# A change to a kernel

A Trainium2 kernel in raw Bass. Each change is traced through the code before it is run; then its result is given, and at the end why.

## The inputs

From the reference program:

~~~python
D_MODEL = 1024
BATCH = 1
SEQ = 256
DEPTH = 2
CTX_LEN = 256
GRID_W = 64
EPS = 1e-6
ADA_CHUNKS = 9
D_FF = 2816
FFN_RESIDUAL_WEIGHT = 0.5
D_MIX = D_MODEL
MLA_HEADS = 8
NOPE_DIM = 64
ROPE_DIM = 32
AXIS_DIM = ROPE_DIM // 2
QK_HEAD_DIM = NOPE_DIM + ROPE_DIM
V_HEAD_DIM = 64
Q_LORA = 384
KV_LORA = 256
ATT_WIDTH = MLA_HEADS * V_HEAD_DIM
ROPE_BASE = 10000.0
Q_BLOCK = 128
SG_GROUPS = 4
SG_GROUP_DIM = 64
SG_WIDTH = SG_GROUPS * SG_GROUP_DIM
CHUNK = 128
CONV_WIDTH = 256
CONV_K = 3
OFF_KV = Q_LORA
OFF_KPE = OFF_KV + KV_LORA
OFF_SG = OFF_KPE + ROPE_DIM
OFF_CONV = OFF_SG + 2 * SG_WIDTH
MIX_IN_DIM = OFF_CONV + 3 * CONV_WIDTH
HEAD_DIM = 64
D_MIX_2 = D_MODEL
D_MLSTM = D_MIX_2 // 2
D_NA = D_MIX_2 - D_MLSTM
H_MLSTM = D_MLSTM // HEAD_DIM
H_NA = D_NA // HEAD_DIM
N_GATE = 4 * H_MLSTM
D_IN = 4 * D_MLSTM + 3 * D_NA + N_GATE
MLSTM_CHUNK = 64
NA_ROWS_MAX = 8
NA_COLS = 16
D_FF_2 = 4 * D_MODEL
N_MOD = 6
F_BIAS_LO = 3.0
F_BIAS_HI = 6.0
_drawn_inputs = setup_inputs
def setup_inputs(seed=0):
    out = dict(first_inputs(seed))
    for name, value in second_inputs(seed + 1).items():
        if name != "x":
            out[name + "_2"] = value
    return out
def setup_inputs(seed=0):
    import zlib
    import numpy as np
    out = dict(_drawn_inputs(seed))
    spreads = {}
    factors = {'g_ffn1': 8.0,
     'g_mix': 5.236,
     'g_q_lat': 8.0,
     'g_kv_lat': 6.754,
     'g_q_head': 8.0,
     'g_k_head': 8.0,
     'g_sgu': 55.233,
     'b_spatial': 50.897,
     'g_out': 5.562,
     'g_ffn2': 8.0,
     'norm1_g_2': 6.916,
     'mlstm_norm_g_2': 64.0,
     'rpb_2': 50.088,
     'norm2_g_2': 4.84,
     'final_g_2': 8.116}
    for name, (base, spread) in spreads.items():
        noise = np.random.default_rng([zlib.crc32(name.encode()), seed]).standard_normal(out[name].shape)
        drawn = base * np.exp(spread * noise) if base else spread * noise
        out[name] = jnp.asarray(drawn.astype(out[name].dtype))
    for name, factor in factors.items():
        out[name] = (out[name] * factor).astype(out[name].dtype)
    return out
~~~

## The kernel

This version passes the check below. Parts that the changes do not touch are left out, as marked.

~~~python
from collections import namedtuple
from contextlib import ExitStack
import numpy as np
import concourse.bass as bass
from concourse import mybir
P = 128
D = 1024
DC = D // P
LAT, CTX = 256, 256
TOK = LAT + CTX
HALVES = ((0, LAT, 0), (LAT, TOK, 1))
EPS = 1e-6
GRID_W = 64
D_FF = 2816
PAIRS = D_FF // P
Q_LORA, KV_LORA, ROPE = 384, 256, 32
NOPE, QK, VD = 64, 96, 64
HEADS = 8
SG = 256
CONV = 256
QC, KC = Q_LORA // P, KV_LORA // P
# ... lines 22 to 24 left out
MC = D_MLP // P
HD = 64
HP = 4
CREDIT = 1
RING = 8
UNIT = 1024
# ... lines 31 to 33 left out
ATTN_BANK = 1
# ... lines 35 to 40 left out
ADA_BANKS = (5, 6)
FED_BANK = 7
FED_UP, FED_DOWN, FED_RING = 5, 2, 4
U_SWIGLU, U_DOWN = 2 * PAIRS, PAIRS
MIX_FM = QC + KC + 1 + 6 + 2
U_MIX = MIX_FM + 2
# ... lines 47 to 52 stand in the diff
SPAN = (slice(0, TOK), slice(0, TOK), slice(LAT, TOK), slice(LAT, TOK))
# ... lines 54 to 60 left out
    at, off = {}, 0
    def put(key, width):
        nonlocal off
        at[key] = (off, width)
# ... lines 65 to 79 left out
for _name, _w in (("ident", P), ("ones", P), ("rot1", P), ("cos1", LAT), ("sin1", LAT),
                  ("rot2", P), ("cos2", LAT), ("sin2", LAT), ("ada_sel", 8),
                  ("fed_sel", 8)):
    CONSTS[_name] = (_off, _w)
# ... lines 84 to 90 stand in the diff
                             "shifted", "which", "n", "src", "glu_end", "ada"), defaults=(None,) * 12 + (0,))
class NormSpec:
    pass
def make_plan():
# ... lines 95 to 99 left out
    def phase(kind, **more):
        adds = more.pop("adds")
        ph = Phase(kind=kind, at=Counts(**count), **more)
        for key, n in adds.items():
            count[key] += n
        plan.append(ph)
        return ph
    def norm(what, chunks, tokens, pieces, shifted, layer):
        n = chunks * pieces
        wide = ({"norm2": "mlp"}.get(what, what), layer) in SEVEN
        ada = plan[-1].ada if plan[-1].kind == "down7" else 0
        return phase("norm", what=what, chunks=chunks, tokens=tokens, pieces=pieces, shifted=shifted, layer=layer,
                     ada=ada, adds=dict(ada=ada, fed=ada, sq=chunks, sum=1, std=1, rstd=1, scaled=4 if wide else n, nout=n if shifted else 0))
    def swiglu(layer, which, tokens, ada):
        halves = tokens // LAT
        norm(which, DC, tokens, halves, True, layer)
        if (which, layer) in SEVEN:
# ... lines 117 to 127 left out
    for l in range(2):
        tokens = TOK if l == 0 else LAT
        halves = tokens // LAT
        tiles = tokens // P
        swiglu(l, "ffn1", TOK, 0 if l else FED_UP)
        norm("mix", DC, TOK, 2, True, l)
        phase("mix_in", layer=l, tokens=tokens, tiles=tiles,
              adds=dict(unit=U_MIX + 1, acc=MIX_FM + tiles, evac=MIX_FM + tiles))
        norm("q_lat", QC, tokens, 1, False, l)
        norm("kv_lat", KC, TOK, 1, False, l)
        phase("values", layer=l, tokens=tokens, adds=dict(values=4))
        phase("gating", layer=l, tokens=tokens, tiles=tiles, adds=dict(sg=1))
        norm("sg", 2, tokens, 1, False, l)
# ... lines 141 to 150 stand in the diff
        halves, tiles = tokens // LAT, tokens // P
        norm("norm1", DC, TOK, 2, True, l)
        phase("gates", layer=l, adds=dict(unit=1 + 2 * 4, gates=1))
        phase("pairs", layer=l, tokens=tokens, tiles=tiles, adds=dict(pair=HP, pairtile=2 * HP * tiles))
        phase("mix2", layer=l, which="mix2", tokens=tokens, n=U_OUT, adds=dict(unit=U_OUT, out=4, h=DC * halves))
        norm("norm2", DC, tokens, halves, True, l)
        if ("mlp", l) in SEVEN:
            phase("up7", layer=l, which="mlp", tokens=tokens, n=MC // 2,
                  adds=dict(unit=MC, glu=MC // 2, prep=MC // 2, comb=4, fold=MC // 2))
# ... lines 160 to 167 left out
PLAN, TOTAL = make_plan()
FED = [ph.at.ada - 1 + b for ph in PLAN if ph.kind in ("up7", "norm") for b in range(ph.ada)]
def build(nc, stream, fed_w, head_w, pair_m, pair_n, na_bias, sg_w, masks, consts, params, xT, ctxT, ctx2T, outT):
    units = TOTAL["unit"]
    with ExitStack() as ctx:
        def sb(name, shape):
            return ctx.enter_context(nc.sbuf_tensor(name, shape, F32))
        def sem(name):
            return ctx.enter_context(nc.semaphore(name))
        h = sb("h", [P, DC, TOK])
        xn = sb("xn", [P, DC, TOK])
        ring = sb("ring", [P, RING, UNIT])
# ... lines 180 to 186 left out
        eps = sb("eps", [P, 1])
        root_table = sb("root_table", [1, 1])
        sa = sb("sa", [P, 2, TOK])
        std = sb("std", [P, P])
        rstd = sb("rstd", [P, 3, P])
# ... lines 192 to 194 left out
        mix = sb("mix", [P, 6720])
        mix_at = [0]
        def carve(*shape):
            n = int(np.prod(shape))
            part = mix[:, mix_at[0]:mix_at[0] + n]
            mix_at[0] += n
            if len(shape) == 1:
                return part
            names = "abcd"[:len(shape)]
            return part.rearrange(f"p ({' '.join(names)}) -> p {' '.join(names)}",
                                  **{k: v for k, v in zip(names[1:], shape[1:])})
# ... lines 206 to 210 left out
        probs = sb("probs", [P, 2, TOK])
        probsT = sb("probsT", [P, 2, TOK])
        nmax = sb("nmax", [P, 4])
        rsum = sb("rsum", [P, 4])
        rinv = sb("rinv", [P, 4])
# ... lines 216 to 222 stand in the diff
        mix_at[0] = 0
        tri = carve(2, P)
        nabias = carve(2, 2, LAT)
# ... lines 226 to 232 left out
        PS = ctx.enter_context(nc.psum_tensor("PS", [P, 8, 512], F32))
        qlat, kvlat = arena[:, 0:3, :], arena[:, 3:5, :]
        cv = arena[:, 5:11, :]
        sgu = arena[:, 11:13, :]
        merged = arena[:, 13:21, :]
# ... lines 238 to 240 left out
        hval = arena[:, 25:29, :]
        hqk = arena[:, 29:31, :]
# ... lines 243 to 249 stand in the diff
        g_a = arena[0:64, 8, :]
# ... lines 251 to 268 left out
        ident, ones = const("ident"), const("ones")
        weights_in = [sem(f"weights_in{s}") for s in range(RING)]
        weights_used = sem("weights_used")
        params_in = sem("params_in")
        x_in = sem("x_in")
# ... lines 274 to 281 left out
        ada_done = sem("ada_done")
# ... lines 283 to 287 left out
        glu_done = sem("glu_done")
        out_ready = sem("out_ready")
        h_ready = sem("h_ready")
        norm_sq = sem("norm_sq")
        norm_sum = sem("norm_sum")
        norm_std = sem("norm_std")
        norm_rstd = sem("norm_rstd")
        norm_spread = sem("norm_spread")
        norm_scaled = sem("norm_scaled")
# ... lines 297 to 315 left out
        head_rotated = sem("head_rotated")
# ... lines 317 to 319 left out
        head_rope = sem("head_rope")
        score_ready = sem("score_ready")
        max_ready = sem("max_ready")
        exp_done = sem("exp_done")
        probs_turned = sem("probs_turned")
# ... lines 325 to 332 stand in the diff
        seven_comb = sem("seven_comb")
# ... lines 334 to 413 left out
        def beside(ph):
            i = PLAN.index(ph)
            return PLAN[i + 1:i + 8]
# ... lines 417 to 426 stand in the diff
        def unit_at(ph, j):
# ... lines 428 to 459 left out
        def out_bank(m):
            return (m + 4) % 8
# ... lines 462 to 467 left out
        def h_wait(eng, ph, c):
            if ph.at.h == 0:
                eng.wait_ge(x_in, 32)
            else:
                last = last_down(ph)
                eng.wait_ge(h_ready, last.at.h + (c + 1) * (last.tokens // LAT))
# ... lines 474 to 484 stand in the diff
            with sp.Fori(1, whole) as i:
                for s in range(RING):
                    sp.wait_ge(weights_used, i * RING + (s - RING + 2))
                    sp.dma_start(ring[:, s, :], stream[bass.ds(i * RING + s, 1)].rearrange("o p n -> p (o n)"))\
                        .then_inc(weights_in[s], 16)
            for u in range(whole * RING, units):
                sp.wait_ge(weights_used, u - RING + 2)
# ... lines 492 to 554 left out
        def _(pe):
            def unit_in(u0, j, i=0, rounds=1):
                u = u0 + j
                pe.wait_ge(weights_in[u % RING], i * (16 * rounds) + 16 * (u // RING + 1))
                return u % RING
# ... lines 560 to 591 left out
            def ada_turn(ph, block, i=0):
                banks = ADA_BANKS
                pe.wait_ge(ada_done, i + (ph.at.ada + block))
                pe.wait_ge(ada_row, i + (ph.at.ada + block + 1))
                for c in range(4):
                    m = pe.matmul(PS[:, banks[1], 8 * c:8 * c + 8], adarow[:, c * P:(c + 1) * P], const("ada_sel"),
# ... lines 598 to 611 stand in the diff
                if ph.ada:
                    pe.wait_ge(h_ready, ph.at.h)
                    fed_sum(ph, 0, 5, ph.at.ada)
                for n, q in enumerate(in_a_row(ph)):
                    pe.wait_ge(norm_rstd, q.at.rstd + 1)
# ... lines 617 to 630 stand in the diff
            def spread(src, bank, tokens):
                rows = tokens // 4
# ... lines 633 to 764 left out
            def mix2(ph):
# ... lines 766 to 769 left out
                for k in LATE_ROWS:
                    for m_ in range(DC):
                        m = mix2_row(ph, k, m_)
                        if k == 3:
                            if m_ in (0, 2, 4):
                                m.then_inc(weights_used, 1)
                        elif m_ % 2:
                            m.then_inc(out_ready, 1)
# ... lines 778 to 797 stand in the diff
                        m = pe.matmul(PS[:, out_bank(m_), 0:ph.tokens], ring[:, s, m_ * P:(m_ + 1) * P], rhs,
                                      start=isinstance(i, int) and k == 0, stop=True, skip_group_check=True)
                        if m_ == 0:
                            m.then_inc(weights_used, 1)
                        if m_ % 2:
                            m.then_inc(out_ready, 1)
# ... lines 804 to 871 left out
            def project(ph, p, j):
                if j == 0:
                    pe.wait_ge(headw_in, p * 16 + 16 * (ph.at.head + 1))
                src, n, o, cols = ((qlat, QC, 0, ph.tokens), (kvlat, KC, QC, TOK))[j]
                for k in range(n):
                    m = pe.matmul(PS[:, j, 0:cols], headw[:, (o + k) * P:(o + k + 1) * P], src[:, k, 0:cols],
                                  start=k == 0, stop=k == n - 1)
                m.then_inc(head_qk, 1)
# ... lines 880 to 897 left out
            def heads_before(ph):
                tiles, H0, T0 = ph.tiles, ph.at.head, ph.at.headtile
                def rotate(j, sem_):
                    pe.matmul(PS[:, 7 - j, 0:LAT], const("rot1"), qkraw[:, j, 0:LAT], start=True, stop=True)\
# ... lines 902 to 909 stand in the diff
                        for t in range(4 if j else tiles):
                            m = pe.matmul(PS[32 * t:32 * t + 32, j, 0:P], ones[:, 0:32],
                                          qkt[:, j, t * P:(t + 1) * P], start=True, stop=True)
                        m.then_inc(head_ss, 1)
                def spread_roots(p):
                    pe.wait_ge(head_rstd, p * 2 + (2 * H0 + 2))
                    for j in range(2):
                        m = spread(hrstd[:, j, :], j, TOK if j else ph.tokens)
                    m.then_inc(head_spread, 1)
                return rotate, sums, spread_roots
            def heads(ph):
                tiles, H0, T0 = ph.tiles, ph.at.head, ph.at.headtile
                rotate, sums, spread_roots = heads_before(ph)
                def scores(i, t):
                    keys = 0 if t < 2 else LAT
                    if t >= 2:
                        pe.wait_ge(exp_done, i * tiles + (T0 + t - 1))
# ... lines 927 to 993 stand in the diff
                    xn_in(ph, k)
                    m = pe.matmul(PS[:, 0, :], ring[:, s, k * P:(k + 1) * P], xn[:, k, :],
                                  start=k == 0, stop=k == DC - 1)
                    if k == 0:
                        m.then_inc(weights_used, 1)
                m.then_inc(gate_mm, 1)
                pe.wait_ge(ada_done, ph.at.ada)
# ... lines 1001 to 1055 left out
                def scores(i, t):
                    cols = SPAN[t]
                    for e in range(2):
                        r = slice(64 * e, 64 * e + 64)
                        keys = keys5[r, P:P + TOK] if t == 0 else keys5[r, cols]
                        pe.matmul(PS[:, pm_bank(2 * t + e), cols], qkraw[r, 0, t * P:(t + 1) * P], keys,
                                  start=True, stop=True).then_inc(pm_score, 1)
# ... lines 1063 to 1069 left out
                def turned(i, n, made, copied, turned_):
                    pe.wait_ge(made, i * per + (N0 + n + 1))
                    if n >= 1:
                        pe.wait_ge(copied, i * per + (N0 + n))
                    for k in range(4 - len(KEYS[n // 2]), 4):
                        m = pe.transpose(PS[:, 0, k * P:(k + 1) * P], probs[:, n % 2, k * P:(k + 1) * P], ident)
                    m.then_inc(turned_, 1)
# ... lines 1077 to 1125 left out
                    def beside(spot):
                        if not last:
                            mlstm_products(ph, i + 1, 3 * DC * spot // spots, 3 * DC * (spot + 1) // spots)
                            return
                        for k, m_ in rows[len(rows) * spot // spots:len(rows) * (spot + 1) // spots]:
                            m = mix2_row(after, k, m_)
                            if (k, m_) == rows[0]:
                                m.then_inc(weights_used, 1)
# ... lines 1134 to 1157 left out
            def mlp(ph):
                def eight(i, first):
                    for j in range(RING):
                        pe.wait_ge(relu_read, i * RING + (ph.at.silu + j - 3))
                        fm_unit(unit_in(ph.at.unit, j, i), j % 4, ph.tokens, ph if first and j == 0 else None)
                eight(0, True)
                with pe.Fori(1, MC // RING) as i:
                    eight(i, False)
            pe.wait_ge(setup_done, 1)
# ... lines 1167 to 1173 stand in the diff
        @block.scalar
        def _(act):
            chain = [0]
            def link(ins):
                chain[0] += 1
                ins.then_inc(act_chain, 1)
# ... lines 1180 to 1187 stand in the diff
                           ACT.Silu).then_inc(cond_ready, 1)
            def ada_copy(ph, block, i=0, bank=ADA_BANKS[0], row=0):
                act.wait_ge(ada_mm, i + (ph.at.ada + block))
                act.activation(adarow2[:, row, :], PS[:, bank, :], ACT.Copy).then_inc(ada_row, 1)
            def norm_copy(ph, c):
# ... lines 1193 to 1198 stand in the diff
                act.activation(squares(ph)[:, c, 0:ph.tokens], norm_spec(ph).src[:, c, 0:ph.tokens], ACT.Square)\
                    .then_inc(norm_sq, 1)
            def std_of(ph):
                s = norm_spec(ph)
                act.wait_ge(norm_sum, ph.at.sum + 1)
                if ph.at.rstd:
                    act.wait_ge(norm_rstd, ph.at.rstd)
# ... lines 1206 to 1212 stand in the diff
                link(act.activation(root_table[:, :], eps[0:1, :], ACT.Sqrt))
                if s.src is h and s.bank == 2 and last_down(ph).which == "mlp":
                    act.wait_ge(h_ready, ph.at.h)
                for c in range(ph.chunks):
                    if s.src is h:
# ... lines 1218 to 1223 stand in the diff
                            if cnd == 0:
                                norm_copy(ph, c)
                            act.wait_ge(norm_scaled, ph.at.scaled + 2 * cnd + c // 4 + 1)
# ... lines 1227 to 1352 left out
            def heads(ph):
                tiles, T0 = ph.tiles, ph.at.headtile
                raw, roots = heads_before(ph)
                def exps(i, t):
                    k = 0 if t < 2 else LAT
                    act.wait_ge(max_ready, i * tiles + (T0 + t + 1))
                    act.activation(probs[:, t % 2, k:TOK], PS[:, 2 + t % 2, k:TOK], ACT.Exp,
                                   bias=nmax[:, t:t + 1], accum_out=rsum[:, t:t + 1]).then_inc(exp_done, 1)
                def turned(i, t):
                    k = 0 if t < 2 else LAT
                    act.wait_ge(probs_turned, i * tiles + (T0 + t + 1))
# ... lines 1364 to 1369 stand in the diff
                        raw(i + 1)
                    turned(i, 0)
                    if not last:
                        roots(i + 1)
                    if tiles > 2:
# ... lines 1375 to 1395 stand in the diff
                o, _ = COLS[("b_gate", ph.layer)]
# ... lines 1397 to 1403 left out
            def pairs(ph):
# ... lines 1405 to 1516 left out
                weigh(0, 1)
# ... lines 1518 to 1525 stand in the diff
        @block.vector
        def _(dve):
            chain = [0, None, 0]
            def link(ins):
                chain[0] += 1
                ins.then_inc(dve_chain, 1)
                if chain[1] is None:
                    dve.wait_ge(dve_chain, chain[0])
                else:
                    dve.wait_ge(dve_chain, chain[1] * chain[2] + chain[0])
            def loop(i, per):
                chain[1], chain[2] = i, per
                return chain[0]
            def loop_end(start, times):
                assert chain[0] - start == chain[2], (chain[0] - start, chain[2])
                chain[0] = start + chain[2] * times
                chain[1] = None
# ... lines 1543 to 1555 left out
            def ada_add(ph, block, i=0, bank=ADA_BANKS[1]):
                ob, _ = COLS["b_ada"]
                first = ph.at.ada - 1 + block
                out = mod[:, bass.ds(i * 32 + 32 * first, 32)]
                bias = par[:, bass.ds(i * DC + (ob + DC * first), DC)]
                dve.wait_ge(ada_turned, i + (first + 1))
                tt(out.rearrange("p (h c j) -> p h c j", h=2, c=4),
                   PS[:, bank, 0:32].rearrange("p (c h j) -> p h c j", c=4, h=2),
# ... lines 1564 to 1569 stand in the diff
                s = norm_spec(ph)
                if ph.shifted:
                    dve.wait_ge(ada_done, s.blocks + 1)
                    if ph.at.scaled:
                        dve.wait_ge(norm_scaled, ph.at.scaled)
                    if ph.at.nout:
# ... lines 1576 to 1581 stand in the diff
                while PLAN[PLAN.index(ph) - 1 - place].kind == "norm":
                    place += 1
                dve.reciprocal(rstd[0:rows, place, :], std[0:rows, :]).then_inc(norm_rstd, 1)
                if before_seven(ph):
                    dve.wait_ge(norm_spread, ph.at.rstd + 1)
# ... lines 1587 to 1875 left out
            def heads_before(ph):
# ... lines 1877 to 1890 left out
                def normed(p):
# ... lines 1892 to 1894 left out
                    else:
                        tt(hqk[:, 0, 0:LAT], qkraw[:, 0, 0:LAT], PS[:, 0, 0:LAT], ALU.mult)
                        ins = tt(hqk[:, 1, :], qkraw[:, 1, :], PS[:, 1, :], ALU.mult)
                    ins.then_inc(head_rope, 1)
                return rope, roots, normed
            def heads(ph):
                tiles, T0 = ph.tiles, ph.at.headtile
                rope, roots, normed = heads_before(ph)
                def maxes(i, t):
                    k = 0 if t < 2 else LAT
# ... lines 1905 to 1938 stand in the diff
                dve.wait_ge(gate_mm, G + 1)
# ... lines 1940 to 2051 left out
            def mlp(ph):
                with dve.Fori(0, MC // RING) as i:
                    for j in range(RING):
                        dve.wait_ge(relu_read, i * RING + (ph.at.silu + j + 1))
# ... lines 2056 to 2068 stand in the diff
    return w.reshape(DC, P, m, P).transpose(2, 1, 0, 3).reshape(m, P, UNIT)
def unit_tm(w):
    n = w.shape[1]
    return w.reshape(DC * n // UNIT, UNIT // n, P, n).transpose(0, 2, 1, 3).reshape(-1, P, UNIT)
def unit_rows(w):
    return w.reshape(-1, P, UNIT)
def unit_seven(w):
    pairs = w.shape[0] // (2 * P)
# ... lines 2077 to 2090 left out
    axis = ROPE // 2
# ... lines 2092 to 2136 left out
def layout(x, c, ctx, c_ctx, w_ada, b_ada, g_ffn1, w_ffn1_in, w_ffn1_out, g_mix, w_mix_in, g_q_lat, w_q_up, g_kv_lat,
# ... lines 2138 to 2141 left out
    ada = np.concatenate([unit_ada(w_ada[0]), unit_ada(w_ada[1]), unit_ada(w_ada_2[0]), unit_ada(w_ada_2[1])])
# ... lines 2143 to 2152 left out
        pair_m.append(np.concatenate([fm[j] for j in (q_, k_, o_)], axis=2))
        pair_n.append(np.concatenate([fm[j] for j in (nq, nk)], axis=2))
        gate_units += [unit_tm(np.ascontiguousarray(w[v_])), unit_tm(np.ascontiguousarray(w[nv]))]
        na_bias.append(neighbour_bias(rpb_2[l]))
    parts = []
    for ph in PLAN:
# ... lines 2159 to 2164 left out
        if ph.kind == "up7":
            w = unit_fm(w_mlp1_2[l - 2] if ph.which == "mlp" else
                        interleaved((w_ffn1_in if ph.which == "ffn1" else w_ffn2_in)[l]))
            parts.append(w)
# ... lines 2169 to 2176 stand in the diff
            parts += [unit_fm(q), unit_fm(kv), unit_fm(padded(kpe, NOPE, P)),
# ... lines 2178 to 2197 left out
        np.repeat(b_spatial[l], 64, axis=0).reshape(2, P, P).transpose(1, 0, 2).reshape(P, 2 * P)], axis=1)
# ... lines 2199 to 2217 left out
    return dict(pair_m=np.concatenate(pair_m), pair_n=np.concatenate(pair_n), na_bias=np.concatenate(na_bias),
                masks=scan_masks(), stream=stream, fed_w=ada[FED].reshape(-1, P, UNIT), head_w=head_w.reshape(2 * HEADS, P, HW), sg_w=sg_w, consts=consts,
                params=params,
                xT=np.ascontiguousarray(x[0].T), ctxT=np.ascontiguousarray(ctx[0].T),
                ctx2T=np.ascontiguousarray(ctx_2[0].T))
# ... lines 2223 to 2232 left out
~~~

## The check

Each version is built for the chip and then run in the instruction-level simulator with its race detector on. The run must end, and the outputs must be finite and agree with the reference within bounds. A version can fail by a data race, a semaphore race, a deadlock, NaN or inf, wrong values, a read of memory that it has not written, or a refusal by the build. The simulator fills memory that was never written with NaN and refuses most reads of bytes that still belong to an earlier tile. The race detector takes semaphore waits and drains, with what follows from them, as order. Queue order serves between TensorE's matmuls and transposes, except in the row-tile case below; on another engine it does not order a compute instruction's write after an earlier compute instruction's read, whatever the distance. It also counts as data races, when nothing orders them, two engines on one PSUM bank and 32-partition quadrant, reads included; two matmuls from different row tiles of one tiling mode into one bank and quadrant; and two Pool instructions in which different Q7 cores both read or both write the same 16 partitions, the cores being counted from each operand's start partition. A wait on an engine's compute instruction covers its earlier compute instructions. Most reads of SBUF or PSUM bytes last written under another tensor's name are refused, padding included.

## Change 1, to the kernel above

~~~diff
--- before.py
+++ after.py
@@ -47,6 +47,8 @@
 FM_BEFORE, FM_BESIDE = QC + KC + 1, 8
 CV_ORDER = ((1, 0), (2, 0), (0, 0), (1, 1), (2, 1), (0, 1))
 U_OUT = DC
+MIX_FIRST = DC // 2
+FREE_TILES, THEN_TILES, ENDED_TILES, NORM_TILE = (4, 1, 2), (6, 7), (0, 3), 5
 EARLY_ROWS, LATE_ROWS = (0, 1, 2, 4, 5, 6), (3, 7)
 EARLY_TILES, NEXT_TILES, LAST_TILES = (6, 7), (2, 3, 4), (0, 5, 1)
 KEYS = ((1, 2, 3, 0), (0, 1, 2, 3), (2, 3), (2, 3))
@@ -84,7 +86,7 @@
     _off += _w
 N_CONSTS = _off
 COUNTED = ("unit", "acc", "evac", "silu", "glu", "out", "h", "sq", "sum", "std", "rstd", "scaled", "nout", "ada",
-           "sg", "head", "headtile", "merge", "gates", "pair", "pairtile", "values",
+           "sg", "head", "headtile", "gates", "pair", "pairtile", "values",
            "fed", "prep", "comb", "fold", "folding", "step")
 Counts = namedtuple("Counts", COUNTED)
 Phase = namedtuple("Phase", ("kind", "at", "layer", "what", "tokens", "tiles", "blocks", "chunks", "pieces",
@@ -141,10 +143,8 @@
         norm("cv", 2, tokens, 1, False, l)
         phase("heads", layer=l, tokens=tokens, tiles=tiles, ada=HEADS - 1,
               adds=dict(unit=(HEADS - 1) * DC, ada=HEADS - 1, head=HEADS, headtile=HEADS * tiles))
-        phase("turn", layer=l, tokens=tokens, tiles=tiles, adds=dict(merge=4))
         norm("attn", 4, tokens, 1, False, l)
-        phase("down", layer=l, which="mix", tokens=tokens, n=U_OUT, src="merged", glu_end=0,
-              adds=dict(unit=U_OUT, out=4 * U_OUT, h=DC * halves))
+        phase("mix1", layer=l, which="mix", tokens=tokens, n=U_OUT, adds=dict(unit=U_OUT, out=4, h=DC * halves))
         swiglu(l, "ffn2", tokens, 0 if l else FED_UP)
     for l in range(2, 4):
         tokens = TOK if l == 2 else LAT
@@ -216,7 +216,7 @@
         gqs = sb("gqs", [P, 1])
         small = sb("small", [P, 64])
         headw = carve(HW)
-        attn_tok = carve(4, HEADS * VD)
+        fed_store = carve(4, HEADS * VD)
         vpad = carve(4, 4, P)
         sgw = carve(6 * P)
         zc = carve(2, 2, LAT + 2)
@@ -243,7 +243,7 @@
         hroots = arena[:, 31, :].rearrange("p (r j n) -> p r j n", r=2, j=2)
         hstd, hrstd = hroots[:, 0], hroots[:, 1]
         hidden = arena
-        fed_sums = ([attn_tok[:, 2 * j:2 * j + 2, :].rearrange("p a n -> p (a n)") for j in range(2)],
+        fed_sums = ([fed_store[:, 2 * j:2 * j + 2, :].rearrange("p a n -> p (a n)") for j in range(2)],
                     [fed_more[:, :], arena[:, 22:24, :].rearrange("p a n -> p (a n)")])
         fed_ring = [arena[:, 24 + 2 * r:26 + 2 * r, :].rearrange("p a n -> p (a n)") for r in range(FED_RING)]
         merged2 = arena[:, 0:8, :]
@@ -325,8 +325,7 @@
         probsT_ready = sem("probsT_ready")
         pv_ready = sem("pv_ready")
         attn_done = sem("attn_done")
-        attn_turned = sem("attn_turned")
-        merge_ready = sem("merge_ready")
+        probs_scaled = sem("probs_scaled")
         out_done = sem("out_done")
         relu_read = silu_done
         seven_prep = sem("seven_prep")
@@ -417,10 +416,10 @@
         def made_beside(ph):
             return ph.kind in ("values", "gating") or ph.kind == "norm" and ph.what in ("q_lat", "kv_lat", "sg", "cv")
         def squares(ph):
-            at = {"q_lat": 25, "kv_lat": 28, "sg": 21, "cv": 23}.get(ph.what, 24)
+            at = {"q_lat": 25, "kv_lat": 28, "sg": 21, "cv": 23, "attn": 5}.get(ph.what, 24)
             return arena[:, at:at + ph.chunks, :]
         def norm_bank(ph):
-            before = [q for q in PLAN[:PLAN.index(ph)] if q.kind in ("down", "down7", "mix2")]
+            before = [q for q in PLAN[:PLAN.index(ph)] if q.kind in ("down", "down7", "mix1", "mix2")]
             return 2 if before and before[-1].kind == "down7" else out_bank(0)
         def before_seven(ph):
             return PLAN.index(ph) + 1 < len(PLAN) and PLAN[PLAN.index(ph) + 1].kind == "up7"
@@ -474,11 +473,13 @@
                 if ph.layer == 2:
                     eng.wait_ge(ctx2_in, 16)
         def last_down(ph):
-            return [q for q in PLAN[:PLAN.index(ph)] if q.kind in ("down", "down7", "mix2")][-1]
+            return [q for q in PLAN[:PLAN.index(ph)] if q.kind in ("down", "down7", "mix1", "mix2")][-1]
         gate_sums = nc.dram_tensor("gate_sums", (64, TOK), F32, kind="Internal").ap()
         block = ctx.enter_context(nc.Block())
         @block.sync
         def _(sp):
+            for at, src in ((0, xT), (LAT, ctxT)):
+                sp.dma_start(h[:, :, at:at + LAT], src.rearrange("(c p) t -> p c t", p=P)).then_inc(x_in, 16)
             for u in range(RING):
                 sp.dma_start(ring[:, u, :], stream[u]).then_inc(weights_in[u], 16)
             whole = units // RING
@@ -598,14 +599,20 @@
                                   start=True, stop=True)
                 m.then_inc(ada_turned, 1)
             def ada(ph):
+                first = PLAN[1]
+                norm_sums(first)
+                norm_roots(first, 0)
                 with pe.Fori(0, ph.blocks) as i:
                     for k in range(0, DC, 2):
                         ada_units(ph, 0, k, k, i)
                     ada_turn(ph, 0, i)
             def norm(ph):
                 s = norm_spec(ph)
-                if ph.at.std:
-                    pe.wait_ge(norm_std, ph.at.std)
+                if ph == PLAN[1]:
+                    return
+                if ph.what == "attn":
+                    return attn_norm(ph)
+                pe.wait_ge(norm_std, ph.at.std)
                 if s.bank == 2 and s.src is h:
                     pe.wait_ge(seven_folded, last_down(ph).at.fold + 3)
                 norm_sums(ph)
@@ -617,14 +624,15 @@
                     spread(rstd[:, n, :], norm_spec(q).bank, q.tokens).then_inc(norm_spread, 1)
                 if ph.ada:
                     fed_sum(ph, 1, 7, ph.at.ada)
-            def norm_sums(ph):
+            def norm_sums(ph, chunks=None):
                 s = norm_spec(ph)
-                for c in range(ph.chunks):
+                for c in chunks or range(ph.chunks):
                     pe.wait_ge(norm_sq, ph.at.sq + c + 1)
                     for t in range(ph.tokens // P):
                         m = pe.matmul(PS[32 * t:32 * t + 32, s.bank, 0:P], ones[:, 0:32],
                                       squares(ph)[:, c, t * P:(t + 1) * P], start=c == 0, stop=c == ph.chunks - 1)
-                m.then_inc(norm_sum, 1)
+                if c == ph.chunks - 1:
+                    m.then_inc(norm_sum, 1)
             def norm_roots(ph, place):
                 pe.wait_ge(norm_rstd, ph.at.rstd + 1)
                 spread(rstd[:, place, :], norm_spec(ph).bank, ph.tokens).then_inc(norm_spread, 1)
@@ -778,20 +786,15 @@
                         else:
                             m.then_inc(weights_used, 1)
             def down(ph):
-                src = hidden if ph.src == "hidden" else merged if ph.layer < 2 else merged2
+                src = hidden
                 head = ph.n % RING or RING
                 def rows(i, k):
                     s = unit_in(ph.at.unit, k, i)
-                    if ph.src == "hidden":
-                        pe.wait_ge(glu_done, i * RING + (ph.glu_end - ph.n + k + 1))
-                    if ph.src == "merged" and ph.layer < 2:
-                        pe.wait_ge(norm_scaled, ph.at.scaled - 4 + min(k, 3) + 1)
+                    pe.wait_ge(glu_done, i * RING + (ph.glu_end - ph.n + k + 1))
                     for m_ in range(DC):
-                        if ph.src == "merged" and ph.layer < 2 and k == 0 and out_bank(m_) == ATTN_BANK:
-                            pe.wait_ge(norm_scaled, ph.at.scaled)
-                        if ph.src == "hidden" and isinstance(i, int) and k == 0 and m_ == 1:
+                        if isinstance(i, int) and k == 0 and m_ == 1:
                             pe.wait_ge(ada_done, ph.at.ada)
-                        if ph.src == "hidden" and isinstance(i, int) and k == 0 and m_ == 4:
+                        if isinstance(i, int) and k == 0 and m_ == 4:
                             pe.wait_ge(glu_done, ph.glu_end)
                         rhs = src[:, k, 0:ph.tokens] if isinstance(i, int) else \
                             src[:, bass.ds(i * RING + k, 1), 0:ph.tokens].rearrange("p o n -> p (o n)")
@@ -902,8 +905,8 @@
                         .then_inc(sem_, 1)
                 def sums(p):
                     pe.wait_ge(head_raw, p * 2 + (2 * H0 + 1))
-                    if not isinstance(p, int):
-                        pe.wait_ge(attn_done, p * tiles + (T0 - tiles + CREDIT))
+                    if p:
+                        pe.wait_ge(attn_done, p - 1 + (H0 + CREDIT))
                     rotate(0, head_rot)
                     for j in range(2):
                         pe.wait_ge(head_sq, p * 2 + (2 * H0 + j + 1))
@@ -927,67 +930,126 @@
                     pe.matmul(PS[:, 2 + t % 2, keys:TOK], hqk[:, 0, t * P:(t + 1) * P], hqk[:, 1, keys:TOK],
                               start=True, stop=True).then_inc(score_ready, 1)
                 def turned(i, t):
-                    pe.wait_ge(exp_done, i * tiles + (T0 + t + 1))
+                    pe.wait_ge(probs_scaled, i * tiles + (T0 + t + 1))
                     for k in range(0 if t < 2 else 2, 4):
                         m = pe.transpose(PS[:, 4, k * P:(k + 1) * P], probs[:, t % 2, k * P:(k + 1) * P],
                                          ident)
                     m.then_inc(probs_turned, 1)
-                def values(i, t, last):
-                    k0 = 0 if t < 2 else 2
-                    pe.wait_ge(probsT_ready, i * tiles + (T0 + t + 1))
-                    pe.wait_ge(attn_done, i * tiles + (T0 + t + CREDIT))
-                    if t == 0 and not last:
-                        pe.wait_ge(head_rotated, i + (H0 + 2))
+                def values(i, pair, last):
+                    k0 = 2 * pair
+                    pe.wait_ge(probsT_ready, i * tiles + (T0 + 2 * pair + 2))
+                    if pair == 0:
+                        pe.wait_ge(attn_done, i + (H0 + CREDIT))
+                        if not last:
+                            pe.wait_ge(head_rotated, i + (H0 + 2))
                     for k in range(k0, 4):
-                        m = pe.matmul(PS[:, 7, 0:VD], probsT[:, t % 2, k * P:(k + 1) * P],
-                                      hval[:, k, bass.ds(i * VD, VD)], start=k == k0, stop=k == 3)
+                        for e in range(2):
+                            m = pe.matmul(PS[64 * e:64 * e + 64, 7, pair * P:(pair + 1) * P],
+                                          hval[:, k, i * VD:(i + 1) * VD], probsT[:, e, k * P:(k + 1) * P],
+                                          start=k == k0, stop=k == 3)
                     m.then_inc(pv_ready, 1)
-                def iteration(i, last):
-                    fill = (lambda k: None) if last else (lambda k: ada_units(ph, 0, k, k, i))
+                def iteration(i):
+                    fill = lambda k: ada_units(ph, 0, k, k, i)
                     pe.wait_ge(head_rope, i + (H0 + 1))
                     scores(i, 0)
                     scores(i, 1)
-                    if not last:
-                        project(ph, i + 1, 0)
-                        project(ph, i + 1, 1)
+                    project(ph, i + 1, 0)
+                    project(ph, i + 1, 1)
                     if tiles == 2:
                         fill(0)
                     turned(i, 0)
-                    if not last:
-                        sums(i + 1)
+                    sums(i + 1)
                     fill(0 if tiles > 2 else 2)
-                    values(i, 0, last)
                     if tiles > 2:
                         scores(i, 2)
                         turned(i, 1)
                         scores(i, 3)
                         fill(2)
-                        values(i, 1, last)
+                        values(i, 0, False)
                         fill(4)
                         turned(i, 2)
+                        fill(6)
+                        turned(i, 3)
+                        spread_roots(i + 1)
                     else:
+                        turned(i, 1)
                         fill(4)
-                        turned(i, 1)
-                    fill(6)
-                    if not last:
+                        values(i, 0, False)
+                        fill(6)
                         spread_roots(i + 1)
+                    ada_turn(ph, 0, i)
                     if tiles > 2:
-                        values(i, 2, last)
+                        values(i, 1, False)
+                def last_iteration(i):
+                    attn, out = (PLAN[PLAN.index(ph) + e] for e in (1, 2))
+                    rows = [(k, m_) for m_ in FREE_TILES for k in range(MIX_FIRST, DC)]
+                    spots = 2 * tiles
+                    def beside(spot):
+                        for k, m_ in rows[len(rows) * spot // spots:len(rows) * (spot + 1) // spots]:
+                            m = mix1_row(out, k, m_)
+                            if (k, m_) == rows[0]:
+                                m.then_inc(weights_used, 1)
+                    pe.wait_ge(head_rope, i + (H0 + 1))
+                    scores(i, 0)
+                    scores(i, 1)
+                    pe.wait_ge(norm_scaled, attn.at.scaled)
+                    pe.wait_ge(ada_done, out.at.ada)
+                    norm_sums(attn, range(3))
+                    beside(0)
+                    beside(1)
+                    turned(i, 0)
+                    beside(2)
+                    if tiles > 2:
+                        scores(i, 2)
+                    turned(i, 1)
+                    if tiles > 2:
+                        scores(i, 3)
+                    beside(3)
+                    values(i, 0, True)
+                    if tiles > 2:
+                        beside(4)
+                        turned(i, 2)
+                        beside(5)
+                        beside(6)
                         turned(i, 3)
-                        if not last:
-                            ada_turn(ph, 0, i)
-                    values(i, tiles - 1, last)
-                    if tiles == 2 and not last:
-                        ada_turn(ph, 0, i)
-                with pe.Fori(0, HEADS - 1) as i:
-                    iteration(i, False)
-                iteration(HEADS - 1, True)
-            def turn(ph):
-                pe.wait_ge(attn_done, ph.at.headtile + CREDIT)
-                for c in range(4):
-                    for t in range(ph.tiles):
-                        m = pe.transpose(PS[:, c, t * P:(t + 1) * P], attn_tok[:, t, c * P:(c + 1) * P], ident)
-                    m.then_inc(attn_turned, 1)
+                        beside(7)
+                        values(i, 1, True)
+                for i in range(HEADS - 1):
+                    iteration(i)
+                last_iteration(HEADS - 1)
+            def mix1_row(ph, k, m_):
+                return pe.matmul(PS[:, out_bank(m_), 0:ph.tokens],
+                                 ring[:, unit_in(ph.at.unit, (k - MIX_FIRST) % DC), m_ * P:(m_ + 1) * P],
+                                 merged[:, k, 0:ph.tokens], start=k == MIX_FIRST, stop=True, skip_group_check=True)
+            def attn_norm(ph):
+                out = PLAN[PLAN.index(ph) + 1]
+                first = range(MIX_FIRST, DC)
+                for m_ in THEN_TILES:
+                    for k in first:
+                        mix1_row(out, k, m_)
+                norm_sums(ph, (3,))
+                for m_ in ENDED_TILES:
+                    for k in first:
+                        mix1_row(out, k, m_)
+                norm_roots(ph, 0)
+            def mix1(ph):
+                tiles = [m_ for m_ in range(DC) if m_ != NORM_TILE]
+                for k in range(2):
+                    pe.wait_ge(norm_scaled, ph.at.scaled - 4 + k + 1)
+                    for m_ in tiles:
+                        mix1_row(ph, k, m_)
+                pe.wait_ge(norm_scaled, ph.at.scaled)
+                for k in (*range(MIX_FIRST, DC), 0, 1):
+                    m = mix1_row(ph, k, NORM_TILE)
+                    if k != MIX_FIRST:
+                        m.then_inc(weights_used, 1)
+                for k in range(2, 4):
+                    for m_ in range(DC):
+                        m = mix1_row(ph, k, m_)
+                        if m_ == 0:
+                            m.then_inc(weights_used, 1)
+                        if k == 3 and m_ % 2:
+                            m.then_inc(out_ready, 1)
             def gates(ph):
                 s = unit_in(ph.at.unit, 0)
                 for k in range(DC):
@@ -1167,7 +1229,7 @@
             pe.wait_ge(params_in, 32)
             pe.wait_ge(cond_ready, 1)
             run = dict(ada=ada, norm=norm, swiglu=swiglu, down=down, mix_in=mix_in, heads=heads,
-                       turn=turn, gates=gates, pairs=pairs, mlp=mlp, up7=up7, down7=down7, mix2=mix2)
+                       mix1=mix1, gates=gates, pairs=pairs, mlp=mlp, up7=up7, down7=down7, mix2=mix2)
             for ph in PLAN:
                 if not made_beside(ph):
                     run[ph.kind](ph)
@@ -1180,8 +1242,6 @@
                 act.wait_ge(act_chain, chain[0])
             act.dma_start(cst[:, :], consts).then_inc(params_in, 16)
             act.dma_start(par[:, :], params).then_inc(params_in, 16)
-            act.dma_start(h[:, :, 0:LAT], xT.rearrange("(c p) t -> p c t", p=P)).then_inc(x_in, 16)
-            act.dma_start(h[:, :, LAT:TOK], ctxT.rearrange("(c p) t -> p c t", p=P)).then_inc(x_in, 16)
             act.wait_ge(params_in, 32)
             act.wait_ge(setup_done, 1)
             act.activation(cond[:, :, 0:4], col("cond", None, 0, 4 * DC).rearrange("p (c j) -> p c j", j=4),
@@ -1193,6 +1253,7 @@
                 if ph.ada and c in (1, 3):
                     ada_copy(ph, c // 2, bank=(5, 7)[c // 2], row=c // 2)
             def ada(ph):
+                stats(PLAN[1])
                 with act.Fori(0, ph.blocks) as i:
                     ada_copy(ph, 0, i)
             def square(ph, c):
@@ -1206,7 +1267,7 @@
                 rows = ph.tokens // 4
                 act.activation(std[0:rows, :], PS[0:rows, s.bank, 0:P], ACT.Sqrt, bias=eps[0:rows, :],
                                scale=1.0 / s.dim).then_inc(norm_std, 1)
-            def norm(ph):
+            def stats(ph):
                 s = norm_spec(ph)
                 if ph.at.sum:
                     act.wait_ge(norm_sum, ph.at.sum)
@@ -1218,6 +1279,15 @@
                         h_wait(act, ph, c)
                     square(ph, c)
                 std_of(ph)
+            def norm(ph):
+                s = norm_spec(ph)
+                if ph.what == "attn":
+                    act.wait_ge(attn_done, ph.at.head + CREDIT)
+                    square(ph, 3)
+                    std_of(ph)
+                    return
+                if ph != PLAN[1]:
+                    stats(ph)
                 if before_seven(ph):
                     for a, b, cnd in s.pieces:
                         for c in range(ph.chunks):
@@ -1364,6 +1434,7 @@
                     act.activation(probsT[:, t % 2, k:TOK], PS[:, 4, k:TOK], ACT.Copy)\
                         .then_inc(probsT_ready, 1)
                 def iteration(i, last):
+                    attn = PLAN[PLAN.index(ph) + 1]
                     exps(i, 0)
                     exps(i, 1)
                     if not last:
@@ -1375,21 +1446,20 @@
                         exps(i, 2)
                         turned(i, 1)
                         exps(i, 3)
+                        act.wait_ge(pv_ready, i * (tiles // 2) + (T0 // 2 + 1))
                         turned(i, 2)
                         if not last:
                             ada_copy(ph, 0, i)
+                    if last:
+                        link(act.activation(root_table[:, :], eps[0:1, :], ACT.Sqrt))
                     turned(i, tiles - 1)
                     if tiles == 2 and not last:
                         ada_copy(ph, 0, i)
-                with act.Fori(0, HEADS - 1) as i:
-                    iteration(i, False)
-                iteration(HEADS - 1, True)
-            def turn(ph):
-                for c in range(4):
-                    act.wait_ge(attn_turned, ph.at.merge + c + 1)
-                    act.activation(merged[:, c, 0:ph.tokens], PS[:, c, 0:ph.tokens], ACT.Copy)\
-                        .then_inc(merge_ready, 1)
-                act.wait_ge(merge_ready, ph.at.merge + 4)
+                    if i % 2 == 0 and i:
+                        act.wait_ge(attn_done, ph.at.head + i + CREDIT)
+                        square(attn, i // 2 - 1)
+                for i in range(HEADS):
+                    iteration(i, i == HEADS - 1)
             def gates(ph):
                 G = ph.at.gates
                 act.wait_ge(gate_mm, G + 1)
@@ -1518,8 +1588,8 @@
                 with act.Fori(0, HP - 1) as i:
                     iteration(i, False)
                 iteration(HP - 1, True)
-            run = dict(ada=ada, norm=norm, swiglu=swiglu, down=lambda ph: None, mix2=lambda ph: None, mix_in=mix_in, up7=up7, down7=down7,
-                       heads=heads, turn=turn, gates=gates, pairs=pairs, mlp=mlp)
+            run = dict(ada=ada, norm=norm, swiglu=swiglu, down=lambda ph: None, mix1=lambda ph: None, mix2=lambda ph: None, mix_in=mix_in, up7=up7, down7=down7,
+                       heads=heads, gates=gates, pairs=pairs, mlp=mlp)
             for ph in PLAN:
                 if not made_beside(ph):
                     run[ph.kind](ph)
@@ -1564,6 +1634,14 @@
                    bias.rearrange("p (h c j) -> p h c j", h=2, j=1).broadcast_to([P, 2, 4, 4]),
                    ALU.add).then_inc(ada_done, 1)
             def ada(ph):
+                first = PLAN[1]
+                s = norm_spec(first)
+                dve.wait_ge(norm_std, 1)
+                dve.reciprocal(rstd[:, 0, :], std[:, :]).then_inc(norm_rstd, 1)
+                dve.wait_ge(norm_spread, 1)
+                for c in range(0, first.chunks, 4):
+                    link(tt(s.dst[:, c:c + 4, :], s.src[:, c:c + 4, :],
+                            PS[:, s.bank:s.bank + 1, :].broadcast_to([P, 4, TOK]), ALU.mult))
                 with dve.Fori(0, ph.blocks) as i:
                     ada_add(ph, 0, i)
             def norm(ph):
@@ -1576,6 +1654,11 @@
                         dve.wait_ge(norm_out, ph.at.nout)
                     link(stt(gain.rearrange("p (c j) -> p c j", j=2), s.scale, 1.0,
                              s.g.rearrange("p (c o) -> p c o", o=1).broadcast_to([P, DC, 2]), ALU.add, ALU.mult))
+                if ph == PLAN[1]:
+                    dve.sem_inc(norm_scaled, 4)
+                    up7_prep(PLAN[2], 0)
+                    up7_prep(PLAN[2], 1)
+                    return
                 dve.wait_ge(norm_std, ph.at.std + 1)
                 rows = ph.tokens // 4
                 place = 0
@@ -1905,34 +1988,45 @@
                     dve.wait_ge(score_ready, i * tiles + (T0 + t + 1))
                     dve.tensor_reduce(nmax[:, t:t + 1], PS[:, 2 + t % 2, k:TOK], AXX, ALU.max, negate=True)\
                         .then_inc(max_ready, 1)
-                def outs(i, t):
+                def normalized(i, t):
+                    k = 0 if t < 2 else LAT
                     dve.wait_ge(exp_done, i * tiles + (T0 + t + 1))
                     link(dve.reciprocal(rinv[:, t:t + 1], rsum[:, t:t + 1]))
-                    dve.wait_ge(pv_ready, i * tiles + (T0 + t + 1))
-                    dve.tensor_scalar(attn_tok[:, t, bass.ds(i * VD, VD)], PS[:, 7, 0:VD],
-                                      rinv[:, t:t + 1], None, ALU.mult).then_inc(attn_done, 1)
+                    dve.tensor_scalar(probs[:, t % 2, k:TOK], probs[:, t % 2, k:TOK], rinv[:, t:t + 1], None,
+                                      ALU.mult).then_inc(probs_scaled, 1)
+                def outs(i):
+                    dve.wait_ge(pv_ready, (i + 1) * (tiles // 2) + T0 // 2)
+                    out = merged[64 * (i % 2):64 * (i % 2) + 64, i // 2, 0:ph.tokens]
+                    for e in range(2):
+                        ins = dve.tensor_scalar(
+                            out.rearrange("p (a b n) -> p a b n", b=2, n=P)[:, :, e, :],
+                            PS[64 * e:64 * e + 64, 7, 0:tiles // 2 * P].rearrange("p (a n) -> p a n", n=P),
+                            1.0, None, ALU.mult)
+                    ins.then_inc(attn_done, 1)
                 def iteration(i, last):
                     maxes(i, 0)
                     maxes(i, 1)
+                    normalized(i, 0)
+                    normalized(i, 1)
                     if not last:
                         roots(i + 1)
-                    outs(i, 0)
                     if tiles > 2:
                         maxes(i, 2)
                         maxes(i, 3)
-                        outs(i, 1)
+                        normalized(i, 2)
+                        normalized(i, 3)
+                    if tiles == 2:
+                        outs(i)
                     if not last:
                         normed(i + 1)
+                    if tiles > 2 and not last:
+                        ada_add(ph, 0, i)
                     if tiles > 2:
-                        outs(i, 2)
-                    outs(i, tiles - 1)
-                    if not last:
+                        outs(i)
+                    if tiles == 2 and not last:
                         ada_add(ph, 0, i)
-                with dve.Fori(0, HEADS - 1) as i:
-                    start = loop(i, 2 + tiles)
-                    iteration(i, False)
-                    loop_end(start, HEADS - 1)
-                iteration(HEADS - 1, True)
+                for i in range(HEADS):
+                    iteration(i, i == HEADS - 1)
             def gates(ph):
                 G = ph.at.gates
                 o, _ = COLS[("b_gate", ph.layer)]
@@ -2056,13 +2150,11 @@
                         r = sa[:, j % 2, 0:ph.tokens]
                         tt(hidden[:, bass.ds(i * RING + j, 1), 0:ph.tokens].rearrange("p o n -> p (o n)"), r, r,
                            ALU.mult).then_inc(glu_done, 1)
-            run = dict(ada=ada, norm=norm, swiglu=swiglu, down=down, mix2=down, up7=up7, down7=down7, mix_in=mix_in,
-                       heads=heads, turn=lambda ph: None, gates=gates, pairs=pairs, mlp=mlp)
+            run = dict(ada=ada, norm=norm, swiglu=swiglu, down=down, mix1=down, mix2=down, up7=up7, down7=down7, mix_in=mix_in,
+                       heads=heads, gates=gates, pairs=pairs, mlp=mlp)
             for ph in PLAN:
                 if made_beside(ph):
                     continue
-                if ph.kind == "norm" and ph.what == "attn":
-                    dve.wait_ge(merge_ready, ph.at.merge)
                 run[ph.kind](ph)
 def unit_fm(w):
     m = w.shape[1] // P
@@ -2169,8 +2261,10 @@
         if ph.kind == "down7":
             parts.append(unit_seven(w_mlp2_2[l - 2] if ph.which == "mlp" else
                                     (w_ffn1_out if ph.which == "ffn1" else w_ffn2_out)[l]))
+        if ph.kind == "mix1":
+            parts.append(np.roll(unit_rows(w_mix_out[ph.layer]), -MIX_FIRST, axis=0))
         if ph.kind in ("down", "mix2"):
-            parts.append(unit_rows({"ffn1": w_ffn1_out, "mix": w_mix_out, "ffn2": w_ffn2_out}[ph.which][l] if l < 2
+            parts.append(unit_rows({"ffn1": w_ffn1_out, "ffn2": w_ffn2_out}[ph.which][l] if l < 2
                                    else {"mix2": w_out_2, "mlp": w_mlp2_2}[ph.which][l - 2]))
         if ph.kind == "mix_in":
             q, kv, kpe, sgm, cvm = np.split(w_mix_in[l], cut, axis=1)
~~~

### Trace

1. The diff, in order.
- Constants: `MIX_FIRST`=4 and the tile groups; `merge` leaves `COUNTED`; "turn"+"down" for mix become `mix1` (unit 8, out 4).
- `attn_tok` is renamed `fed_store`; `merge_ready` and `attn_turned` go, `probs_scaled` comes.
- `squares` of attn move to arena 5:9; x loads move from ACT to SP.
- First norm: statistics and scaling run inside `ada` on PE, ACT and DVE.
- PE `norm_sums` takes chunks; `down` keeps only its hidden source.
- PE heads: `turned` waits `probs_scaled`; `values` works per tile pair, output transposed in bank 7; Python loops; last head mixed with `mix1_row`; `attn_norm`, `mix1` are new.
- ACT: a `pv_ready` wait, squares of attn between heads. DVE: `normalized`, `outs` per head into `merged`. Layout: rows of `w_mix_out` rolled by -4.

2. First norm. SP raises `x_in` to 32, which ACT's `h_wait` needs. PE sums into bank out_bank(0)=4; the ada banks are 5 and 6. ACT takes the root, DVE the reciprocal, PE spreads, DVE waits `norm_spread` 1 and scales two groups of four chunks, each under `link`. `dve.sem_inc(norm_scaled, 4)` follows those waits, so the four counts (wide: `scaled=4`) stand for finished data. PE returns early for `PLAN[1]`, so nothing is summed twice. Closed.

3. Tile banks. Tiles (4,1,2) use out_bank 0, 5, 6; (6,7) use 2, 3; (0,3) use 4, 7; tile 5 uses bank 1, where attn's sums and spread live. Banks 0 and 1 were last read by `normed(7)`, covered by `head_rope`. Banks 5 and 6 are covered by `pe.wait_ge(ada_done, out.at.ada)`. Banks 2 and 3 start after the last `values` call, whose `probsT_ready` wait covers ACT's exps. Bank 7 starts after `norm_sums(ph, (3,))`; ACT made that square after `attn_done`. Tile 5 waits `norm_scaled` in full. Each tile's first row is k=4 with start set. Closed.

4. Unit counts of `mix1`. Increments: one at rows[0], five in tile 5 (k=5,6,7,0,1), two at k=2 and 3 with m_=0: 8, equal to `unit=U_OUT`. Unit U+7 needs `weights_used` at U+1, which rows[0] gives. The increment at tile 5, k=5 comes after the last use of k=4 in every tile, and so on for the others. `np.roll(..., -4)` puts row 4 first, matching `(k - MIX_FIRST) % DC`. `out_ready` gets 4, as the plan says; the waits in DVE's `down` are left out. Nothing further can be settled there.

5. `values` and `outs`. lhsT is hval [128 keys, 64], rhs is probsT [128 keys, 128 queries], output 64 partitions from 64e, columns pair*128. The starts of e=0 and e=1 clear different quadrants; pair 1's start clears bits only, after pair 0 is complete. `outs` puts tile 2a+e at token block 2a+e and head i at partition 64*(i%2), chunk i//2: the right feature order. `pv_ready` gives tiles//2 per head; DVE waits (i+1)*(tiles//2)+T0//2. PE waits `attn_done` i+H0+1 before writing bank 7, meaning heads below i are copied out. `sums(p)` waits H0+p, so head p-2 is out before bank 7 is rotated into. Closed.

6. Buffers `probs`, `rinv` and `probsT`. `exps(i,2)` rewrites probs slot 0: it waits `max_ready`, behind `score_ready` of `scores(i,2)`, which PE issues after `turned(i,0)`; matmuls complete in order, so those reads are over. `rinv` is rewritten after `exp_done`, whose ACT instruction followed this head's `max_ready` from DVE, later than the old read. ACT's `turned(i,2)` overwrites probsT slot 0 behind the new `pv_ready` wait. All three close.

7. Bank 4, the landing place of the probability transposes. PE writes `PS[:, 4, k * P:(k + 1) * P]` for every t, and ACT reads `PS[:, 4, k:TOK]` into probsT, then raises `probsT_ready`. Question: what keeps the transposes of tile t+1 behind ACT's read of tile t? Before the change PE ran `values(i, 0, last)` between `turned(i, 0)` and `turned(i, 1)`, and its `probsT_ready` wait for T0+1 gave that order. That call is gone; the next `probsT_ready` wait is `i * tiles + (T0 + 2 * pair + 2)`, after `turned(i, 1)`.

8. The last head, layer 0, tiles=4, i=7, T0=0, is nearly fully printed. PE: `turned(7,0)` raises `probs_turned` to 29; `beside(2)` waits on `weights_in` only (SP loads, gated by PE's own count); `scores(7,2)` waits `exp_done` 29; `turned(7,1)` waits `probs_scaled` 30. ACT: exps(7,0), exps(7,1), then the bank 4 read for tile 0, then exps(7,2). `probs_scaled` 30 comes from DVE's `normalized(7,1)`, which waits `exp_done` 30, raised by exps(7,1). That instruction stands before ACT's bank 4 read. So no wait of PE reaches that read, and the transposes of tile 1 may overwrite bank 4 while ACT copies tile 0.

9. Could an ordinary head be saved by its other calls? In i=0 PE does `turned(0,0)`, `sums(1)`, `fill(0)`, `scores(0,2)`, `turned(0,1)`. `sums` waits `head_raw` and `head_sq`, from raw(1), which ACT runs before `turned(0,0)`. `spread_roots`, whose `head_rstd` would cover more, comes later. `ada_units` is left out, but the last head does not use it. `turned(i,2)` then `turned(i,3)` has the same hole: `probs_scaled` for tile 3 follows exps(i,3), ahead of ACT's `turned(i,2)`. `turned(i,2)` itself is fine, behind `values(i,0)`. With tiles=2 the pair 0, 1 is open too.

10. The access is a TensorE write against a ScalarE read, all four quadrants of one bank. The Trainium skill's PSUM page says that this pairing collides, raises `PSUM_COLLISION` and mostly returns wrong data to the reader, since the hardware does not arbitrate. PE's queue order says nothing about ACT.

11. Weighing. The first norm, mix tiles, weight counts, output layout and probsT reuse close. The unordered rewrite of bank 4 stands on printed lines, recurs in every head, and rests on missing order rather than on a particular timing. If timing let it pass unseen the values would be right, but the race detector goes by waits. The forecast is a data race on PSUM bank 4 between PE's `turned(i, t+1)` and ACT's copy of tile t.

Verdict before the run: it fails with a data race (chance of passing: 5 in 100).

### Result

The version failed with a data race.

~~~text
PsumBankConflict: PSUM bank conflict (core 0): PE WRITE(PS) and the earlier Activation READ(PS) both use PSUM bank 4, partitions 0-31, and nothing orders them: the earlier instruction is Activation instruction #164 and engine PE is only synchronized with Activation instructions through #163.
Prior Instruction I-11328 : ACT Activation wait:S[probs_turned]>=1 out=[dt.float32@probsT_set:[[1024, 128], [1, 512]]] in=[dt.float32@PS_set+2048:[[4096, 128], [1, 512]], 0, 1, 0] func=ActivationFunctionType.Copy  update:S[probsT_ready]++1
Current Instruction I-2244 :  PE Matmult wait:S[probs_scaled]>=2 out=[dt.float32@PS_set+2048:[[4096, 128], [1, 128]]] in=[dt.float32@cst_set:[[1552, 128], [1, 128]], dt.float32@probs_set+512:[[1024, 128], [1, 128]]] start_tensor_calc=True stop_tensor_calc=True is_transpose=True tile_size=(128, 128) tile_position=(0, 0) 
~~~

## Trying a fix

Steps 7 to 9 already found this fault. PE `Matmult` I-2244, waiting `probs_scaled` 2, is tile 1 of head 0; Activation I-11328, waiting `probs_turned` 1, is ACT's bank 4 copy of tile 0, instruction #164, one beyond PE's knowledge of #163. A repair can supply `probsT_ready` before tile t's transposes.

~~~diff
--- before.py
+++ after.py
@@ -932,4 +932,6 @@
                 def turned(i, t):
                     pe.wait_ge(probs_scaled, i * tiles + (T0 + t + 1))
+                    if t:
+                        pe.wait_ge(probsT_ready, i * tiles + (T0 + t))
                     for k in range(0 if t < 2 else 2, 4):
                         m = pe.transpose(PS[:, 4, k * P:(k + 1) * P], probs[:, t % 2, k * P:(k + 1) * P],
~~~

`probsT_ready` at i * tiles + T0 + t means tile t-1 has left bank 4, in ordinary and last heads, for two and four tiles; tile 0 stays behind `values` of the previous head. No count changes. ACT's copy of tile t-1 needs only earlier PE work, and `turned(i, 2)` on ACT needs `values(i, 0)`, issued before `turned(i, 3)`, so no cycle is visible. The main risk is a second fault in left-out lines that this race hid. Chance of passing: 77 in 100.

The patched version passed the check.

The run bears out the added order. It cures the fault: only the overlap of tile t's transposes with the copy of tile t-1 goes; no chip ran it. For t = 2 the wait repeats `values(i, 0)`'s. The forecast's "stays behind `values` of the previous head" fails for head 0. "needs only earlier PE work" is false: tile 1's copy follows `exps(i, 2)`, which waits DVE's `max_ready`.

## Why change 1 failed

The deciding rule, from the check's text, is that two engines on one PSUM bank and quadrant need order, and a wait on the input's producer gives it only as far as that producer had come. Before the change, the `probsT_ready` wait in the per-tile `values` protected these lines. A chip can be harmed (not run): the Trainium skill's PSUM page reports wrong data for a TensorE write overlapping a ScalarE read.

The trace in hindsight. The forecast was right. Step 7 decided it by listing the wait that left with the old `values` call, and step 8 showed that `probs_scaled` reaches ACT only as far as `exps`. Step 8 worked head 7, and its counts 29 and 30 recount correctly; the run stopped in head 0, the case step 9 took up. Step 9 had to leave `ada_units` open because its lines are left out; the message settles for the `fill(0)` of head 0 that nothing there reaches the copy; the later `fill` calls stay open. The `out_ready` waits in step 4 also rested on left-out lines, and the patched version passes with them unchanged.

To carry over. When consumer calls are merged or moved later between two writes of a single PSUM bank, list the waits they carried and check that the second write still waits for the other engine's read of the first; a wait on the input's producer may stop short of that read.
